# A change to a kernel

A Trainium2 kernel in raw Bass. Each change is traced through the code before it is run; then its result is given, and at the end why.

## The inputs

From the reference program:

~~~python
D_MODEL = 1024
BATCH = 1
SEQ = 256
DEPTH = 1
CHUNK = 64
N_META = 16
N_HEADS = 8
HEAD_DIM = 64
V_HEAD_DIM = 2 * HEAD_DIM
ATT_QK = N_HEADS * 2 * HEAD_DIM
ATT_V = N_HEADS * V_HEAD_DIM
CONV_CH = D_MODEL
CONV_K = 31
D_FF = 2816
FFN_CONV_K = 3
QB = 128
NEG_INF = -1e30
IN_COLS = 2 * ATT_QK + ATT_V + 2 * CONV_CH + 2 * D_MODEL
N_MEM = 256
EPS = 1e-6
NEG = -1e30
A_HEADS = 16
A_HEAD_DIM = 64
A_WIDTH = A_HEADS * A_HEAD_DIM
MOBA_BLOCK = 256
MOBA_TOPK = 3
MOBA_Q_CHUNK = 32
ROPE_THETA = 10000.0
B_HEADS = 8
B_KEY_DIM = 128
B_VAL_DIM = D_MODEL // B_HEADS
B_KEY_WIDTH = B_HEADS * B_KEY_DIM
B_VAL_WIDTH = B_HEADS * B_VAL_DIM
HGRN_CHUNK = 64
X_HEADS = 4
X_HEAD_DIM = D_MODEL // X_HEADS
FFN_HIDDEN = ((8 * D_MODEL + 3 * 256 - 1) // (3 * 256)) * 256
IN_WIDTHS = (A_WIDTH, A_WIDTH, A_WIDTH, B_KEY_WIDTH, B_KEY_WIDTH, B_VAL_WIDTH, B_VAL_WIDTH, D_MODEL, D_MODEL)
IN_WIDTH = A_WIDTH * 3 + B_KEY_WIDTH * 2 + B_VAL_WIDTH * 2 + D_MODEL * 2
def setup_inputs(seed=0):
    out = dict(first_inputs(seed))
    for name, value in second_inputs(seed + 1).items():
        if name != "x":
            out[name + "_2"] = value
    return out
def setup_inputs(seed=0):
    import zlib
    import numpy as np
    out = dict(_drawn_inputs(seed))
    spreads = {}
    factors = {'lambda_k1': 3.355,
     'lambda_q2': 3.542,
     'conv_dw_b': 3.691,
     'conv_ln_b': 6.857,
     'ffn_dw_b': 3.499,
     'norm_mix_g_2': 5.071,
     'hgrn_lb_logits_2': 3.103,
     'hgrn_norm_g_2': 8.0,
     'norm_x_g_2': 8.0,
     'norm_mem_g_2': 8.0,
     'norm_ffn_g_2': 16.42,
     'final_norm_g_2': 7.768}
    for name, (base, spread) in spreads.items():
        noise = np.random.default_rng([zlib.crc32(name.encode()), seed]).standard_normal(out[name].shape)
        drawn = base * np.exp(spread * noise) if base else spread * noise
        out[name] = __import__('jax').numpy.asarray(drawn.astype(out[name].dtype))
    for name, factor in factors.items():
        out[name] = (out[name] * factor).astype(out[name].dtype)
    return out
~~~

## The kernel

This version passes the check below. Parts that the changes do not touch are left out, as marked.

~~~python
from contextlib import ExitStack
import concourse.bass as bass
from concourse import mybir
F32 = mybir.dt.float32
F32R = mybir.dt.float32r
I32 = mybir.dt.int32
ALU = mybir.AluOpType
ACT = mybir.ActivationFunctionType
AX = mybir.AxisListType.X
P = 128
D = 1024
KB = D // P
# ... lines 13 to 17 left out
TQ = T1 - Q0
HEADS = 8
# ... lines 20 to 35 left out
TABLE = [
# ... lines 37 to 40 left out
    ("inv_freq", 1), ("eps6", 1), ("eps5", 1), ("causal", P), ("level_masks", len(LEVELS) * P),
# ... lines 42 to 48 left out
PHASES = [
    ("heads1", 4, (0, 1, 2, 3, 0, 1, 2, 3), (2,) * 8),
    ("mem_v", 1, (0, 1, 2, 3), (2,) * 4),
# ... lines 52 to 69 left out
SPLIT = ("heads1", "mem_v", "up1", "up1_end", "down1", "down1_end", "forget", "heads2", "mix_out2", "cross_q", "up2", "up2_end", "down2", "down2_end")
# ... lines 71 to 74 left out
BANKS = {"heads1": (0, 1, 2) * 5 + (1,), "mem_v": (0, 1, 2, 0, 1, 2, 0, 1), "heads2": (0, 1) * 8}
CONV_BANK = 3
# ... lines 77 to 111 left out
    def before(self, phase, i, t):
        _, _, _, used, _, _, _, banks = self.at[phase]
        b = banks[t]
        return i * banks.count(b) + (1 + used[b] + banks[:t].count(b))
STREAM = Stream()
CREDITED = ("tile_read", "bank_full", "bank_read", "probs_ready", "level_ready", "decay_ready", "conv_ready", "act_ready")
# ... lines 118 to 126 left out
BODY[('vector', 'heads1')] = {'bank_full4': 4, 'dve_step': 79, 'bank_read4': 4, 'bank_full6': 4, 'conv_ready': 2}
# ... lines 128 to 134 left out
class Tally:
    def __init__(self, engine):
        self.engine, self.base, self.inside, self.i, self.body = engine, {}, {}, None, {}
    def before(self, sem, k=1):
        v = self.now(sem)
        (self.base if self.i is None else self.inside)[sem.name] = \
            (self.base if self.i is None else self.inside).get(sem.name, 0 if self.i is not None else credit(sem.name)) + k
        return v
    def next(self, sem, k=1):
        self.before(sem, k)
        return self.now(sem)
    def now(self, sem, but=0):
        v = self.base.get(sem.name, credit(sem.name)) - but
        if self.i is not None:
# ... lines 149 to 163 left out
def blocks_kernel(nc, a):
    ctx = ExitStack()
    with ctx:
# ... lines 167 to 178 left out
        xT = sb("xT", [P, KB, T1])
        sq = sb("sq", [P, KB, T1])
        k_mem = sb("k_mem", [P, KB, SEQ])
        v_mem = sb("v_mem", [P, 2, D])
        glu = sb("glu", [P, KB, TAPS - 1 + T1])
        conv = sb("conv", [P, KB, TQ])
        branch = sb("branch", [P, 3 * KB, TQ])
# ... lines 186 to 188 left out
        root = sb("root", [P, T1])
# ... lines 190 to 192 left out
        x_high = rounded("x_high", [P, KB, T1], "xT")
        x_low = rounded("x_low", [P, KB, TQ], "glu")
        act_high = rounded("act_high", [P, FT, SEQ], "act")
        act_low = rounded("act_low", [P, FT, TQ], "branch")
# ... lines 197 to 200 left out
        ps = ctx.enter_context(nc.psum_tensor("ps", [P, 8, 512], F32))
# ... lines 202 to 215 left out
        qT = carve(work, 0, 2, TQ)
# ... lines 217 to 225 left out
        qM = carve(work, 4598, HEADS, LEAD)
        kM = carve(work, 4614, HEADS, META)
        sM = carve(work, 0, 2 * HEADS, META)
        aM = carve(work, 256, HEADS, META)
        aMT = carve(work, 384, HEADS, LEAD)
# ... lines 231 to 234 left out
        att_root = carve(actf, 2048, 2, 4 * TQ)
        vM = carve(actf, 4608, D)
        bT = conv_f = conv[:, :, :].rearrange("p a b -> p (a b)")
        bT = carve(conv_f, 0, HEADS, SEQ)
        gluf = glu[:, :, :].rearrange("p a b -> p (a b)")
        kh = carve(gluf, 0, HEADS, SEQ)
        attf = branch[:, :, :].rearrange("p a b -> p (a b)")[:, 2 * KB * TQ:3 * KB * TQ]
# ... lines 242 to 245 left out
        sqf = sq[:, :, :].rearrange("p a b -> p (a b)")
# ... lines 247 to 284 left out
        bank_full = {b: sem(f"bank_full{b}") for b in range(2, 8)}
        bank_read = {b: sem(f"bank_read{b}") for b in range(2, 8)}
        dve_step, act_step, pool_step = sem("dve_step"), sem("act_step"), sem("pool_step")
        consts_ready = sem("consts_ready")
        squared, rooted, normed = sem("squared"), sem("rooted"), sem("normed")
        max_ready, probs_ready = sem("max_ready"), sem("probs_ready")
        kv_ready = sem("kv_ready")
        conv_ready = sem("conv_ready")
        meta_shift, meta_exp, meta_probs, meta_T, meta_done = (sem(n) for n in ("meta_shift", "meta_exp", "meta_probs", "meta_T", "meta_done"))
        att_gated = sem("att_gated")
        centered, conv_root, conv_scaled, conv_act = (sem(n) for n in ("centered", "conv_root", "conv_scaled", "conv_act"))
# ... lines 296 to 319 left out
        def _(sp):
            for k in range(0, KB, 2):
                sp.dma_start(res[:, k:k + 2, :], a["h_in"][:, k:k + 2, :]).then_inc(res_in, 16)
            for s in [*tile_read, *bank_full.values(), *bank_read.values(), probs_ready, level_ready, decay_ready, conv_ready, *act_ready]:
                sp.sem_inc(s, 1)
            last = [[] for _ in range(RING)]
            def load(phase, i, c, free):
                first, _, _, _, _, slots, _, _ = STREAM.at[phase]
                for sem_, value in free:
                    sp.wait_ge(sem_, value)
                sp.dma_start(ring[:, slots[c], :], a["weights"][i * len(slots) + (first + c)]).then_inc(landed[slots[c]], 16)
# ... lines 331 to 356 left out
            sp.dma_start(a["out"], xT[:, :, 0:SEQ]).then_inc(out_sent, 16)
            sp.wait_ge(out_sent, 16)
        @block.tensor
        def _(pe):
            n = Tally("tensor")
            def tile(phase, i, t, moving, width, ready=None):
# ... lines 363 to 367 left out
                for k in range(KB):
                    if ready is not None and t == 0:
                        pe.wait_ge(ready[0], ready[1] + k)
# ... lines 371 to 373 left out
            def by_token(phase, i, t, first, src, extra=None):
# ... lines 375 to 379 left out
                if extra:
                    for k in range(KB):
                        pe.matmul(ps[0:extra, b, CW:2 * CW], src(k, 0, extra), ring[:, slot, k * CW:(k + 1) * CW],
                                  start=k == 0, stop=k == KB - 1)
                for k in range(KB):
                    mm = pe.matmul(ps[:, b, 0:CW], src(k, first, P), ring[:, slot, k * CW:(k + 1) * CW],
                                   start=k == 0, stop=k == KB - 1)
                mm.then_inc(tile_done, 1)
            def channel_sum(bank, src, width, ready, order=tuple(range(KB))):
                hold(pe, bank_read[bank], n.now(bank_read[bank]))
                for k in order:
                    pe.wait_ge(ready, n.next(ready))
                    mm = pe.matmul(ps[:, bank, 0:width], ones, src[:, k, 0:width], start=k == order[0], stop=k == order[-1])
                mm.then_inc(bank_full[bank], 1)
            def norm_sum(width, src=sq):
                hold(pe, rooted, n.before(rooted))
                channel_sum(4, src, width, squared)
# ... lines 397 to 433 left out
            def split_chunk(phase, i, c, width, first=None, x_low=x_low):
                high, low = weight_parts(phase, c)
                banks = [STREAM.bank(phase, 2 * c + e) for e in range(2)]
                def products(es, w, x, begin=False, end=False, ready=None):
                    for k in range(KB):
                        if ready:
                            pe.wait_ge(ready, first + k + 1)
# ... lines 441 to 445 left out
                if first is not None:
# ... lines 447 to 449 left out
                    products((0, 1), high, x_high, begin=True, ready=x_high_ready)
                    wait_low(phase, i, c)
                    products((0, 1), low, x_high)
                    products((0, 1), high, x_low, end=True, ready=x_low_ready)
# ... lines 454 to 484 left out
            with pe.Fori(0, 4) as i:
                n.enter("heads1", i)
                def proj(t):
                    if t in (0, 1, 10, 11, 12, 13):
                        split_tile("heads1", i, t, x_high, x_low1, TQ, Q0)
                    elif t in (4, 5):
                        split_by_token("heads1", i, t, META + P * (t % 2), x_high, x_low1, extra=t == 5)
                    elif t < 10:
                        split_tile("heads1", i, t, x_high, x_low1, T1)
                    else:
                        pe.wait_ge(x_low_ready, 2 * KB)
                        split_tile("heads1", i, t, mem_high, mem_low, SEQ)
                for t in range(6):
                    proj(t)
                pe.wait_ge(kv_ready, n.next(kv_ready))
                scores1(0)
                for u in range(3):
                    proj(6 + 2 * u)
                    proj(7 + 2 * u)
                    if u >= 1:
                        values1(u - 1)
                    turn1(u)
                    scores1(u + 1)
                proj(12)
                proj(13)
                values1(2)
                turn1(3)
                proj(14)
                values1(3)
                proj(15)
                n.leave(4)
            for j in range(2 * HEADS):
                m, h = j // HEADS, j % HEADS
                if j == 0:
                    hold(pe, bank_read[4], n.now(bank_read[4]))
                mm = pe.matmul(ps[0:LEAD, 4 + m, h * META:(h + 1) * META], qM[HD * m:HD * m + HD, h, :],
                               kM[HD * m:HD * m + HD, h, :], start=True, stop=True)
            mm.then_inc(bank_full[4], 1)
            def mem_v(t):
                split_by_token("mem_v", 0, t, P * (t % 2), mem_high, mem_low)
            mem_v(0)
            mem_v(1)
            mem_v(2)
            mem_v(3)
            pe.wait_ge(meta_probs, 1)
            hold(pe, bank_read[6], n.now(bank_read[6]))
            for h in range(HEADS):
                mm = pe.transpose(ps[0:META, 6, LEAD * h:LEAD * h + LEAD], aM[0:LEAD, h, :], ident[0:LEAD, 0:LEAD])
            mm.then_inc(bank_full[6], 1)
            mem_v(4)
            pe.wait_ge(meta_T, 1)
            hold(pe, bank_read[7], n.before(bank_read[7]))
            for h in range(HEADS):
# ... lines 538 to 556 stand in the diff
                tile("mix_out1", 0, t, lambda k: xT[:, k, 0:TQ], TQ, ready=(mixed, 1))
            norm_sum(TQ)
            def ffn(up, down, width, count):
                split_chunk(up, 0, 0, width, first=INPUTS["ffn" + up[-1]] * KB)
                for c in range(1, 4):
                    split_chunk(up, 0, c, width)
                with pe.Fori(1, 5) as i:
                    for c in range(4):
                        split_chunk(up, i, c, width)
                for c in range(2):
                    split_chunk(up + "_end", 0, c, width)
                def chunk(phase, i, c, first, last):
                    high, low = weight_parts(phase, c)
                    kb = i * 8 + 2 * c if phase == down else 16 + 2 * c
                    pe.wait_ge(hidden_low, (count - 1) * FT + kb + 2)
                    pe.wait_ge(split_high, STREAM.split(phase, i, c) * 2)
                    for step_, (w, x) in enumerate(((high, act_high), (high, act_low), (low, act_high))):
                        if step_ == 2:
                            wait_low(phase, i, c)
                        for kk in range(2):
                            for t in range(KB):
                                mm = pe.matmul(ps[:, DOWN_BANK + t // 2, t % 2 * SEQ:(t % 2 + 1) * SEQ],
                                               w[:, kk * D + t * P:kk * D + t * P + P], x[:, kb + kk, 0:SEQ],
                                               start=first and step_ == 0 and kk == 0 and t % 2 == 0,
                                               stop=last and step_ == 2 and kk == 1, skip_group_check=True)
                                if last and step_ == 2 and kk == 1 and t % 2 == 1:
                                    mm.then_inc(tile_done, 1)
                    if not last:
                        mm.then_inc(tile_done, 1)
                for c in range(4):
                    chunk(down, 0, c, c == 0, False)
                for c in range(4):
                    chunk(down, 1, c, False, False)
                for c in range(3):
                    chunk(down + "_end", 0, c, False, c == 2)
                norm_sum(SEQ)
            ffn("up1", "down1", TQ, 1)
            norm_sum(SEQ)
            split_chunk("forget", 0, 0, SEQ, first=INPUTS["mix2"] * KB, x_low=x_low2)
            for c in range(1, 4):
                split_chunk("forget", 0, c, SEQ, x_low=x_low2)
            def rotate(i, src, t):
                hold(pe, bank_read[2], n.before(bank_read[2]))
                for b in range(2):
                    pe.wait_ge(tile_read[b], STREAM.before("heads2", i, t + b) + 1)
                pe.matmul(ps[:, 2, :], col("rotate", 0, P), src[:, :, :].rearrange("p a b -> p (a b)"),
                          start=True, stop=True).then_inc(bank_full[2], 1)
            def scores2(j):
# ... lines 605 to 710 left out
            for t in range(4):
                tile("branch_a", 0, t, lambda k: ya[:, k, :], SEQ, ready=(bank_read[6], ya_first + 1))
            head_sums(lambda j: sq[:, j, 0:SEQ], SEQ, squared)
            for t in range(4, 8):
                tile("branch_a", 0, t, lambda k: ya[:, k, :], SEQ)
                if t == 5:
                    head_sums(lambda j: sq[:, 4 + j, 0:SEQ], SEQ, squared)
            for t in range(8):
                tile("branch_b", 0, t, lambda k: oh[:, k, :], SEQ, ready=(hgrn_ready, 1))
            split_chunk("mix_out2", 0, 0, SEQ, first=INPUTS["mixed2"] * KB)
# ... lines 721 to 750 left out
            for h in range(4):
                split_chunk("cross_q", 0, h, SEQ, first=INPUTS["cross"] * KB if h == 0 else None)
# ... lines 753 to 768 left out
        def _(sc):
            n = Tally("scalar")
            def act_fn(out, src, fn, sem_, **kw):
                ins = sc.activation(out, src, fn, **kw)
                ins.then_inc(sem_, 1)
                n.before(sem_)
                return ins
            def copy_tile(phase, i, t, out, src, scale=1.0, fn=ACT.Copy):
                b = STREAM.bank(phase, t)
                sc.wait_ge(tile_done, STREAM.done(phase, i, t))
                sc.activation(out, src, fn, scale=scale).then_inc(tile_read[b], 1)
            def root_of_mean(bank, width, count, eps, out, sem_):
                sc.wait_ge(bank_full[bank], n.next(bank_full[bank]))
                sc.activation(out, ps[:, bank, 0:width], ACT.Sqrt, bias=col(eps), scale=1.0 / count).then_inc(sem_, 1)
            def high_parts(phase, i, c, free):
                slot, p = STREAM.at[phase][5][c % len(STREAM.at[phase][5])], STREAM.parity(phase, c)
                sc.wait_ge(landed[slot], STREAM.landed(phase, i, c))
                if free is not None:
# ... lines 787 to 790 left out
            def x_high_parts(dst, src, width, first):
                for k in range(KB):
                    sc.wait_ge(normed, first + k + 1)
                    sc.activation(dst[:, k, 0:width], src[:, k, 0:width], ACT.Copy).then_inc(x_high_ready, 1)
# ... lines 795 to 798 left out
            for k in range(KB):
                act_fn(sq[:, k, :], res[:, k, :], ACT.Square, squared)
            root_of_mean(4, T1, D, "eps6", root[:, :], rooted)
            sc.wait_ge(mem_in, 16)
            for k in range(KB):
                act_fn(k_mem[:, k, :], mem[:, k, :], ACT.Square, squared)
            x_high_parts(x_high, sq, T1, NORMS["mix1"] * KB)
            high_parts("heads1", 0, 0, None)
            high_parts("heads1", 0, 1, None)
            root_of_mean(4, SEQ, D, "eps6", root[:, 0:SEQ], rooted)
# ... lines 809 to 829 left out
            with sc.Fori(0, 4) as i:
# ... lines 831 to 838 left out
                for t in (0, 1):
                    copy_tile("heads1", i, t, qT[:, t, :], ps[:, STREAM.bank("heads1", t), 0:TQ], HD ** -0.5)
# ... lines 841 to 858 left out
                tanh1(6, tanh_b[:, 0, :])
                tanh1(7, tanh_b[:, 1, :])
                ahead1(3)
                turned1(0)
                exps1(1)
                ahead1(4)
                output1(i, 0)
                turned1(1)
                exps1(2)
                tanh1(10, gates[:, i * 2, :])
                tanh1(11, gates[:, i * 2 + 1, :])
                ahead1(5)
                output1(i, 1)
                turned1(2)
                exps1(3)
                tanh1(12, gates[:, i * 2 + KB, :])
                tanh1(13, gates[:, i * 2 + KB + 1, :])
                ahead1(6)
                output1(i, 2)
                turned1(3)
                copy_tile("heads1", i, 14, k_mem[:, i * 2, :], ps[:, STREAM.bank("heads1", 14), 0:SEQ])
                output1(i, 3)
                copy_tile("heads1", i, 15, k_mem[:, i * 2 + 1, :], ps[:, STREAM.bank("heads1", 15), 0:SEQ])
                ahead1(7)
                n.leave(4)
            sc.dma_start(pos_i, a["positions"]).then_inc(pos_in, 16)
            sc.wait_ge(meta_shift, 2)
            sc.activation(sM[0:LEAD, :, :], sM[0:LEAD, :, :], ACT.Exp).then_inc(meta_exp, 1)
            def mem_v(t):
                copy_tile("mem_v", 0, t, v_mem[:, t % 2, t // 2 * CW:(t // 2 + 1) * CW],
                          ps[:, STREAM.bank("mem_v", t), 0:CW])
                if t in (1, 3):
                    high_parts("mem_v", 0, t // 2 + 2, STREAM.done("mem_v", 0, t))
            mem_v(0)
            mem_v(1)
            mem_v(2)
            mem_v(3)
            sc.wait_ge(bank_full[6], n.next(bank_full[6]))
            sc.activation(aMT[0:META, :, :], ps[0:META, 6, 0:LEAD * HEADS].rearrange("p (h q) -> p h q", q=LEAD),
                          ACT.Copy).then_inc(meta_T, 1)
            mem_v(4)
            sc.wait_ge(bank_full[7], n.next(bank_full[7]))
            sc.activation(att[:, :, 0:LEAD], ps[:, 7, 0:LEAD * HEADS].rearrange("p (h q) -> p h q", q=LEAD),
                          ACT.Copy).then_inc(bank_read[7], 1)
            sc.wait_ge(bank_read[7], 1 + 4 * 4 + 1)
            for h in range(HEADS):
                act_fn(sq[:, h, 0:TQ], att[:, h, :], ACT.Square, squared)
# ... lines 906 to 923 stand in the diff
            def down_high(down, between=None):
                free = [STREAM.done(down, d // 4, d % 4) for d in range(8)] + [STREAM.done(down + "_end", 0, 0)]
                for d in range(9):
                    if d + 2 < 8:
                        high_parts(down, (d + 2) // 4, (d + 2) % 4, free[d])
                    else:
                        high_parts(down + "_end", 0, d + 2 - 8, free[d])
                    if between and d == 2:
                        between()
            def squares_of_sum(phase, src, then=None):
                for t in range(KB + 1):
                    for name, c, at, _ in splits_between(phase, then):
                        if t == at:
                            high_parts(name, 0, c, STREAM.done(phase, 0, t - 1))
                    if t < KB:
                        b = STREAM.bank(phase, t)
                        sc.wait_ge(tile_read[b], STREAM.before(phase, 0, t) + 1)
                        act_fn(sq[:, t, 0:src(t).shape[-1]], src(t), ACT.Square, squared)
            squares_of_sum("mix_out1", lambda t: res[:, t, Q0:T1], "up1")
            root_of_mean(4, TQ, D, "eps6", root[:, 0:TQ], rooted)
            x_high_parts(x_high, sq, TQ, NORMS["ffn1"] * KB)
            def ahead(phase, i, c, up):
                free = STREAM.done(phase, i, 2 * c + 1)
                if phase == up:
                    high_parts(up, i, c + 2, free)
                else:
                    high_parts("down" + up[-1], 0, c, free)
            def ffn_taps(up, weights):
                def group(phase, i, j, g):
                    hold(sc, act_ready[g % 2], n.before(act_ready[g % 2], 2))
                    for e in range(4):
                        t = 4 * (g % 2) * (phase == up) + e
                        w = j + e if e < 2 else j + (FT + e - 2)
                        bk = STREAM.bank(phase, t)
                        sc.wait_ge(tile_done, STREAM.done(phase, i, t))
                        act_fn(taps[:, 4 * (g % 2) + e, :], ps[:, bk, 0:SEQ], ACT.Identity, tap0,
                               scale=table[:, bass.ds(w * 3 + AT["ffn_dw_w"], 1)] if not isinstance(w, int) else col("ffn_dw_w", 3 * w),
                               bias=table[:, bass.ds(w + AT["ffn_dw_b"], 1)] if not isinstance(w, int) else col("ffn_dw_b", w))
                        if e == 1:
                            for x in range(2):
                                tx = 4 * (g % 2) * (phase == up) + x
                                sc.wait_ge(tile_read[STREAM.bank(phase, tx)], STREAM.before(phase, i, tx) + 1)
                                act_fn(silu_g[:, 2 * (g % 2) + x, :], taps[:, 4 * (g % 2) + x, :], ACT.Silu, gate_act)
                        if e % 2 == 1:
                            ahead(phase, i, t // 2, up)
                return group
            group = ffn_taps("up1", None)
# ... lines 971 to 976 left out
            def squares_after_down(down, src):
                for t in range(KB):
                    sc.wait_ge(tile_read[t // 2], STREAM.before(down + "_end", 0, t // 2) + 1)
                    act_fn(sq[:, t, 0:SEQ], src(t), ACT.Square, squared)
# ... lines 981 to 989 left out
            root_of_mean(4, SEQ, D, "eps6", root[:, 0:SEQ], rooted)
            for k in range(KB):
                sc.wait_ge(normed, NORMS["final1"] * KB + k + 1)
                act_fn(sq[:, k, 0:SEQ], res2[:, k, :], ACT.Square, squared)
            root_of_mean(4, SEQ, D, "eps6", root[:, 0:SEQ], rooted)
            x_high_parts(x_high, sq, SEQ, NORMS["mix2"] * KB)
# ... lines 996 to 1034 left out
            sc.wait_ge(cum_ready, HEADS)
            with sc.Fori(0, 4) as i:
# ... lines 1037 to 1051 left out
                copy2(2, iN[:, 0, :])
                copy2(3, iN[:, 1, :])
                ahead2(1)
                head_keys(i, 0)
                head_keys(i, 1)
                decay(2)
                decay(3)
                hold(sc, bank_full[4], n.before(bank_full[4], 4))
                copy2(4, q_r[:, 0, :], scale=HD ** -0.5)
                copy2(5, q_r[:, 1, :], scale=HD ** -0.5)
                ahead2(2)
                decay(4)
                decay(5)
                copy2(6, k_r[:, 0, :])
                copy2(7, k_r[:, 1, :])
                ahead2(3)
                decay(6)
                cross_decay(i, 0)
                hold(sc, bank_full[6], n.now(bank_full[6]))
                copy2(8, vA[:, 0, :])
                copy2(9, vA[:, 1, :])
                exps2(0)
                ahead2(4)
                decay(7)
                decay(8)
                hgrn_output(i, 0)
                copy2(10, gates[:, i * 2, 0:SEQ], fn=ACT.Tanh, scale=0.5)
                turned2()
                exps2(1)
                for x in range(9, 13):
                    decay(x)
                copy2(11, gates[:, i * 2 + 1, 0:SEQ], fn=ACT.Tanh, scale=0.5)
                turned2()
                exps2(2)
                ahead2(5)
                decay(13)
                cross_decay(i, 1)
                copy2(12, gates[:, i * 2 + KB, 0:SEQ], fn=ACT.Tanh, scale=0.5)
                output2(i, 0)
                turned2()
                exps2(3)
                copy2(13, gates[:, i * 2 + KB + 1, 0:SEQ], fn=ACT.Tanh, scale=0.5)
                turned2()
                ahead2(6)
                tanh2(14, tanh_o[:, 0, :], tanh_ready)
                hgrn_output(i, 1)
                output2(i, 1)
# ... lines 1099 to 1105 stand in the diff
                for j in range(4):
                    root_of_mean(4 + j, SEQ, P, "eps6", head_root[:, g, j * SEQ:(j + 1) * SEQ], bank_read[4 + j])
            for sem_ in split_low:
                sc.wait_ge(sem_, STREAM.split("heads2", 3, 9))
            for t in range(KB):
                if t in (4, 6):
                    high_parts("mix_out2", 0, t // 2 - 2, STREAM.done("branch_b", 0, t - 1))
                sc.wait_ge(mixed, KB + t + 1)
                sc.activation(x_high[:, t, 0:SEQ], sq[:, t, 0:SEQ], ACT.Copy).then_inc(x_high_ready, 1)
            squares_of_sum("mix_out2", lambda t: res2[:, t, :], "cross_q")
            root_of_mean(4, SEQ, D, "eps6", root[:, 0:SEQ], rooted)
            x_high_parts(x_high, sq, SEQ, NORMS["cross"] * KB)
            def exps_x(h):
                sc.wait_ge(max_ready, n.next(max_ready))
                for blk in range(2):
                    ins = sc.activation(pX[:, blk, :], ps[:, 4, blk * SEQ:(blk + 1) * SEQ], ACT.Exp,
                                        bias=nmax[:, blk:blk + 1], accum_out=rsum[:, blk:blk + 1])
                ins.then_inc(bank_read[4], 1)
            def turned_x(h):
                sc.wait_ge(bank_full[5], n.next(bank_full[5]))
                hold(sc, bank_full[6], n.now(bank_full[6]))
                sc.activation(pXT.rearrange("p a b -> p (a b)"), ps[:, 5, :], ACT.Copy).then_inc(bank_read[5], 1)
            def output_x(h):
                sc.wait_ge(bank_full[6], n.next(bank_full[6]))
                sc.activation(oX[:, 2 * h:2 * h + 2, :], ps[:, 6, :].rearrange("p (e t) -> p e t", t=SEQ), ACT.Copy)\
                  .then_inc(bank_read[6], 1)
            def query_x(h):
                for t in (2 * h, 2 * h + 1):
                    copy_tile("cross_q", 0, t, qX[:, t, :], ps[:, STREAM.bank("cross_q", t), 0:SEQ], SEQ ** -0.5)
                if h < 2:
                    high_parts("cross_q", 0, h + 2, STREAM.done("cross_q", 0, 2 * h + 1))
            query_x(0)
            query_x(1)
            exps_x(0)
            query_x(2)
            turned_x(0)
            exps_x(1)
            output_x(0)
            query_x(3)
            turned_x(1)
            exps_x(2)
            output_x(1)
            turned_x(2)
            exps_x(3)
            output_x(2)
            turned_x(3)
            output_x(3)
            n.next(bank_full[4], 4)
            squares_of_sum("cross_out", lambda t: res2[:, t, :], "up2")
            root_of_mean(4, SEQ, D, "eps6", root[:, 0:SEQ], rooted)
            x_high_parts(x_high, sq, SEQ, NORMS["ffn2"] * KB)
# ... lines 1157 to 1172 left out
            root_of_mean(4, SEQ, D, "eps6", root[:, 0:SEQ], rooted)
        @block.vector
        def _(ve):
# ... lines 1176 to 1179 left out
            def norm(width, src, dst, weight, roots):
                ve.wait_ge(rooted, roots)
                step(ve.reciprocal(rinv[:, 0:width], root[:, 0:width]))
                for k in range(KB):
                    ve.scalar_tensor_tensor(dst(k), src(k), col(weight, k), rinv[:, 0:width], ALU.mult, ALU.mult)\
                      .then_inc(normed, 1)
            def x_low_parts(dst, src, high, width, name):
                for k in range(KB):
                    ve.wait_ge(x_high_ready, INPUTS[name] * KB + k + 1)
                    ve.tensor_tensor(dst[:, k, 0:width], src[:, k, 0:width], high[:, k, 0:width].bitcast(F32), ALU.subtract)\
# ... lines 1190 to 1192 left out
            norm(T1, lambda k: res[:, k, :], lambda k: sq[:, k, :], "norm_mix_w", 1)
            x_low_parts(x_low1, sq, x_high, T1, "mix1")
# ... lines 1195 to 1206 left out
            step(ve.tensor_scalar(neg_lam, neg_lam, -LAMBDA_INIT, None, ALU.add))
# ... lines 1208 to 1212 left out
            def combine1(u):
# ... lines 1214 to 1219 left out
                ve.scalar_tensor_tensor(a1[:, 0:width], ps[:, 5, 0:width], coef[:, 0:1], a1[:, 0:width],
                                        ALU.mult, ALU.add).then_inc(probs_ready, 1)
            def glu1(i, h):
# ... lines 1223 to 1225 left out
                ve.scalar_tensor_tensor(glu[:, i * 2 + h, TAPS - 1:TAPS - 1 + T1], tanh_b[:, h, :], 1.0,
                                        ps[:, b, 0:T1], ALU.add, ALU.mult).then_inc(tile_read[b], 1)
            def pair(j):
                return slice(j, j + 2) if isinstance(j, int) else bass.ds(j, 2)
            def conv_lead(j):
# ... lines 1231 to 1236 left out
                step(ve.tensor_tensor(conv[:, pair(j), 0:LEAD], lead_s, spread(bias, LEAD), ALU.add))
            def conv_taps(j, first, end):
                for k in range(first, end):
                    for h in range(2):
                        w = col("conv_dw_w", (j + h) * TAPS + k)
                        u = glu[:, j + h, META + k:META + k + SEQ]
                        acc = ps[:, CONV_BANK, h * SEQ:(h + 1) * SEQ]
                        if k == 0:
                            hold(ve, conv_ready, n.now(conv_ready))
                            ve.tensor_scalar(acc, u, w, col("conv_dw_b", j + h), ALU.mult, ALU.add)\
                              .then_inc(dve_step, 1)
                            n.before(dve_step)
                        elif k < TAPS - 1:
                            ve.wait_ge(dve_step, n.now(dve_step, 1))
                            ve.scalar_tensor_tensor(acc, u, w, acc, ALU.mult, ALU.add).then_inc(dve_step, 1)
                            n.before(dve_step)
                        else:
                            ve.wait_ge(dve_step, n.now(dve_step, 1 - h))
                            ve.scalar_tensor_tensor(conv[:, j + h, LEAD:TQ], u, w, acc, ALU.mult, ALU.add)\
                              .then_inc(conv_ready, 1)
                if end == TAPS:
                    n.before(conv_ready, 2)
            def pair1(i, earlier):
                if earlier is not None:
                    conv_taps(earlier, 13, 25)
                maxima1(0)
                if earlier is not None:
                    conv_taps(earlier, 25, 27)
                combine1(0)
                if earlier is not None:
                    conv_taps(earlier, 27, 29)
                maxima1(1)
                if earlier is not None:
                    conv_taps(earlier, 29, TAPS)
                combine1(1)
                glu1(i, 0)
                glu1(i, 1)
                maxima1(2)
                ve.wait_ge(tile_read[STREAM.bank("heads1", 9)], STREAM.before("heads1", i, 9) + 1)
                conv_lead(i * 2)
                combine1(2)
                conv_taps(i * 2, 0, 4)
                maxima1(3)
                conv_taps(i * 2, 4, 6)
                combine1(3)
                conv_taps(i * 2, 6, 13)
            n.next(bank_full[4], 2)
            pair1(0, None)
            with ve.Fori(0, 3) as i:
                n.enter("heads1", i)
                pair1(i + 1, i * 2)
                n.leave(3)
            ve.wait_ge(bank_full[4], n.next(bank_full[4]))
            for m in range(2):
                s_m = ps[0:LEAD, 4 + m, 0:HEADS * META].rearrange("p (h k) -> p h k", k=META)
                top = m_max[:, m * HEADS:(m + 1) * HEADS]
                step(ve.tensor_reduce(top, s_m, AX, ALU.max))
                ve.tensor_tensor(sM[0:LEAD, m * HEADS:(m + 1) * HEADS, :], s_m, spread(top, META), ALU.subtract)\
                  .then_inc(meta_shift, 1)
            conv_taps(6, 13, 18)
            ve.wait_ge(meta_exp, 1)
            step(ve.reduce_sum(m_sum, sM[0:LEAD, :, :], AX))
            step(ve.reciprocal(m_sum, m_sum))
            step(ve.tensor_tensor(sM[0:LEAD, :, :], sM[0:LEAD, :, :], spread(m_sum, META), ALU.mult))
# ... lines 1301 to 1309 stand in the diff
                r_g = att_root[:, g, :]
                step(ve.reciprocal(r_g, r_g))
# ... lines 1312 to 1326 stand in the diff
                  .then_inc(tile_read[b], 1)
                ve.wait_ge(tile_read[b], STREAM.before("conv_out", 0, t) + 1)
                ve.tensor_tensor(xT[:, t, 0:TQ], xT[:, t, 0:TQ], att[:, t, :], ALU.add).then_inc(mixed, 1)
            def add_tiles(phase, dst, width, then=None):
                for t in range(KB + 1):
                    for name, c, _, at in splits_between(phase, then):
                        if t == at:
                            low_half(ve, name, 0, c, 0)
                    if t < KB:
                        b = STREAM.bank(phase, t)
                        ve.wait_ge(tile_done, STREAM.done(phase, 0, t))
                        ve.scalar_tensor_tensor(dst(t), ps[:, b, 0:width], HALF[phase], dst(t), ALU.mult, ALU.add)\
                          .then_inc(tile_read[b], 1)
            HALF = {"mix_out1": 0.5, "mix_out2": 0.5, "cross_out": 1.0}
            def low_v(phase, i, c):
                low_half(ve, phase, i, c, 0)
            def down_low(down, between=None):
                for d in range(2, 8):
                    low_v(down, d // 4, d % 4)
                    if between and d == 3:
                        between()
                for d in range(3):
                    low_v(down + "_end", 0, d)
            add_tiles("mix_out1", lambda t: res[:, t, Q0:T1], TQ, "up1")
            norm(TQ, lambda k: res[:, k, Q0:T1], lambda k: sq[:, k, 0:TQ], "norm_ffn_w", 3)
            x_low_parts(x_low, sq, x_high, TQ, "ffn1")
            def behind(phase, i, c, up):
                if phase == up:
                    low_v(up, i, c + 2)
                else:
                    low_v("down" + up[-1], 0, c)
            def group1(phase, i, j, g):
                for e in range(4):
                    t = 4 * (g % 2) * (phase == "up1") + e
                    w = j + e if e < 2 else j + (FT + e - 2)
                    b = STREAM.bank(phase, t)
                    acc = taps[:, 4 * (g % 2) + e, :]
                    def tap(k):
                        return table[:, bass.ds(w * 3 + (AT["ffn_dw_w"] + k), 1)] if not isinstance(w, int) else \
                            col("ffn_dw_w", 3 * w + k)
                    ve.wait_ge(tap0, n.next(tap0))
                    step(ve.scalar_tensor_tensor(acc, ps[:, b, 1:SEQ + 1], tap(1), acc, ALU.mult, ALU.add))
                    ve.scalar_tensor_tensor(acc, ps[:, b, 2:SEQ + 2], tap(2), acc, ALU.mult, ALU.add)\
                      .then_inc(tile_read[b], 1)
                    if e >= 2:
                        ve.wait_ge(tile_read[b], STREAM.before(phase, i, t) + 1)
                        ve.wait_ge(gate_act, n.next(gate_act))
                        ve.tensor_tensor(branch[:, j + (e - 2), 0:SEQ], silu_g[:, 2 * (g % 2) + e - 2, :], acc, ALU.mult)\
# ... lines 1375 to 1383 left out
            def add_down(down, dst):
                for b in range(4):
                    ve.wait_ge(tile_done, STREAM.done(down + "_end", 0, 2 + b))
                    ve.tensor_tensor(dst(b), ps[:, DOWN_BANK + b, :].rearrange("p (t s) -> p t s", s=SEQ), dst(b), ALU.add)\
                      .then_inc(tile_read[b], 1)
            def tables1():
# ... lines 1390 to 1393 left out
                step(ve.tensor_scalar(turns, ang, 0.15915494309189535, MAGIC, ALU.mult, ALU.add))
                step(ve.tensor_scalar(turns, turns, -MAGIC, None, ALU.add))
                for part in TWO_PI:
                    step(ve.scalar_tensor_tensor(ang, turns, -part, ang, ALU.mult, ALU.add))
                ve.tensor_scalar(sin, ang, -PI_IN, PI_IN, ALU.max, ALU.min).then_inc(angle_ready, 1)
                step(ve.tensor_scalar(ang, ang, 1.5707963267948966, None, ALU.add))
                step(ve.tensor_scalar(over, ang, 3.141592653589793, -6.283185307179586, ALU.is_gt, ALU.mult))
                step(ve.tensor_tensor(ang, ang, over, ALU.add))
# ... lines 1402 to 1407 left out
                step(ve.tensor_tensor(lb_t[:, 16:24], lb_t[:, 0:8], lb_t[:, 8:16], ALU.add))
                step(ve.reciprocal(lb_t[:, 16:24], lb_t[:, 16:24]))
                step(ve.tensor_tensor(lb, lb_t[:, 0:8], lb_t[:, 16:24], ALU.mult))
                step(ve.tensor_scalar(one_lb, lb, -1.0, 1.0, ALU.mult, ALU.add))
# ... lines 1412 to 1416 left out
            norm(SEQ, lambda k: res2[:, k, :], lambda k: sq[:, k, 0:SEQ], "norm_mix_g_2", 5)
            ve.wait_ge(split_low[1], STREAM.split("down1_end", 0, 0))
            x_low_parts(x_low2, sq, x_high, SEQ, "mix2")
            low_v("forget", 0, 1)
            for t in range(KB):
                b = STREAM.bank("forget", t)
                ve.wait_ge(tile_read[b], STREAM.before("forget", 0, t) + 1)
                step(ve.tensor_scalar(bT[:, t, :], bT[:, t, :], one_lb[:, t:t + 1], lb[:, t:t + 1], ALU.mult, ALU.add))
                step(ve.tensor_scalar(kh[:, t, :], bT[:, t, :], -KEY_SCALE, KEY_SCALE, ALU.mult, ALU.add))
# ... lines 1426 to 1429 left out
            with ve.Fori(0, HEADS) as i:
                n.enter("cumulate", i)
                for half in range(2):
                    part = bT[:, i, half * P:half * P + P]
                    ins = ve.tensor_tensor_scan(part, ones, part, 0.0, ALU.mult, ALU.add)
                ins.then_inc(cum_ready, 1)
                n.leave(HEADS)
# ... lines 1437 to 1476 left out
            def rope2(x, bank):
# ... lines 1478 to 1481 left out
                ve.tensor_tensor(x, x, rope_t, ALU.add).then_inc(bank_read[bank], 1)
            def maxima2(j):
                ve.wait_ge(bank_full[4], n.next(bank_full[4]))
                blocks = ps[:, 4, 0:4 * P].rearrange("p (a b) -> p a b", b=P)[:, 0:3:2, :]
                step(ve.tensor_tensor(blocks, blocks, col("causal", 0, P).rearrange("p (o b) -> p o b", o=1).to_broadcast([P, 2, P]),
                                      ALU.add))
# ... lines 1488 to 1494 left out
            def silu2(i, t, x, tanh, out):
                b = STREAM.bank("heads2", t)
                ve.wait_ge(tanh_ready, n.next(tanh_ready))
                ve.scalar_tensor_tensor(out, tanh, 1.0, ps[:, b, 0:SEQ], ALU.add, ALU.mult).then_inc(tile_read[b], 1)
# ... lines 1499 to 1550 left out
            def gate_a(ts):
                for t in ts:
                    b = STREAM.bank("branch_a", t)
                    ve.wait_ge(tile_done, STREAM.done("branch_a", 0, t))
                    ve.scalar_tensor_tensor(xT[:, t, 0:SEQ], gates[:, t, 0:SEQ], 1.0, ps[:, b, 0:SEQ], ALU.add, ALU.mult)\
# ... lines 1556 to 1567 left out
            def low_mixed(t):
                ve.wait_ge(x_high_ready, INPUTS["mixed2"] * KB + t + 1)
                ve.tensor_tensor(x_low[:, t, 0:SEQ], sq[:, t, 0:SEQ], x_high[:, t, 0:SEQ].bitcast(F32), ALU.subtract)\
                  .then_inc(x_low_ready, 1)
            for t in range(KB):
                b = STREAM.bank("branch_b", t)
                ve.wait_ge(tile_done, STREAM.done("branch_b", 0, t))
                ve.scalar_tensor_tensor(branch_t[:, t % 2, :], gates[:, KB + t, 0:SEQ], 1.0, ps[:, b, 0:SEQ], ALU.add, ALU.mult)\
                  .then_inc(tile_read[b], 1)
                ve.wait_ge(tile_read[b], STREAM.before("branch_b", 0, t) + 1)
                ve.tensor_tensor(sq[:, t, 0:SEQ], xT[:, t, 0:SEQ], branch_t[:, t % 2, :], ALU.add).then_inc(mixed, 1)
# ... lines 1579 to 1584 left out
            norm(SEQ, lambda k: res2[:, k, :], lambda k: sq[:, k, 0:SEQ], "norm_x_g_2", 6)
            x_low_parts(x_low, sq, x_high, SEQ, "cross")
# ... lines 1587 to 1599 left out
            norm(SEQ, lambda k: res2[:, k, :], lambda k: sq[:, k, 0:SEQ], "norm_ffn_g_2", 7)
            x_low_parts(x_low, sq, x_high, SEQ, "ffn2")
# ... lines 1602 to 1619 left out
            norm(SEQ, lambda k: res2[:, k, :], lambda k: xT[:, k, 0:SEQ], "final_norm_g_2", 8)
        @block.gpsimd
        def _(gp):
# ... lines 1623 to 1664 left out
            for c in range(4):
                both("mem_v", 0, c)
# ... lines 1667 to 1671 left out
            gp.wait_ge(cum_ready, HEADS)
# ... lines 1673 to 1701 left out
def kernel(**inputs):
# ... lines 1703 to 1706 left out
    every = list(range(0, D, CW))
    w1, w2 = x["w_in"][0], x["w_in_2"][0]
    stream = []
    for i in range(4):
        stream += chunks_of(w1, [s * D + i * CW for s in (0, 1, 2, 4, 3, 5, 6)])
        stream += chunks_of(x["wkv_x_2"][0], [i * CW])
    stream += chunks_of(x["wkv_x_2"][0], [D + c for c in every])
    stream += chunks_of(x["w_conv_out"][0], every) + chunks_of(x["w_out"][0], every)
    def ffn(up, down):
        for j in range(0, FF, CW):
            stream.extend(chunks_of(up, [j, FF + j]))
        v = down.reshape(FT // 2, 2, P, D)
        stream.extend(v[c].transpose(1, 0, 2).reshape(P, -1) for c in range(FT // 2))
    ffn(x["w_up"][0], x["w_down"][0])
    stream += chunks_of(w2, [4 * D + c for c in every])
    for i in range(4):
        stream += chunks_of(w2, [s * D + i * CW for s in (3, 5, 0, 1, 2, 7, 8, 6)])
# ... lines 1724 to 1746 left out
    put("eps5", 1e-5)
# ... lines 1748 to 1771 left out
    return y.transpose(1, 0, 2).reshape(D, SEQ).T[None]
~~~

## The check

Each version is built for the chip and then run in the instruction-level simulator with its race detector on. The run must end, and the outputs must be finite and agree with the reference within bounds. A version can fail by a data race, a semaphore race, a deadlock, NaN or inf, wrong values, a read of memory that it has not written, or a refusal by the build. The simulator fills memory that was never written with NaN and refuses most reads of bytes that still belong to an earlier tile.

## Change 1, to the kernel above

~~~diff
--- before.py
+++ after.py
@@ -538,19 +538,22 @@
                 mm = pe.matmul(ps[:, 7, LEAD * h:LEAD * h + LEAD], vM[0:META, h * P:h * P + P], aMT[0:META, h, :],
                                start=True, stop=True)
             mm.then_inc(bank_full[7], 1)
-            mem_v(5)
-            def head_sums(src, width, ready):
+            def head_sums(src, width, ready, first=None):
                 for b in range(4, 8):
                     hold(pe, bank_read[b], n.before(bank_read[b]))
-                    pe.wait_ge(ready, n.next(ready))
+                    pe.wait_ge(ready, n.next(ready) if first is None else first + b - 3)
                     pe.matmul(ps[:, b, 0:width], ones, src(b - 4), start=True, stop=True).then_inc(bank_full[b], 1)
-            head_sums(lambda j: sq[:, j, 0:TQ], TQ, squared)
+            pe.wait_ge(conv_ready, 1 + KB)
+            channel_sum(CONV_BANK, conv, TQ, conv_ready)
+            mem_v(5)
+            att_first = n.before(squared, HEADS)
+            head_sums(lambda j: sq[:, j, 0:TQ], TQ, squared, att_first)
+            pe.wait_ge(centered, KB)
+            channel_sum(CONV_BANK, xT, TQ, squared)
+            n.before(bank_read[CONV_BANK])
             mem_v(6)
-            head_sums(lambda j: sq[:, 4 + j, 0:TQ], TQ, squared)
-            channel_sum(4, conv, TQ, conv_ready)
+            head_sums(lambda j: sq[:, 4 + j, 0:TQ], TQ, squared, att_first + 4)
             mem_v(7)
-            channel_sum(5, sq, TQ, squared)
-            n.before(bank_read[5])
             for t in range(8):
                 tile("conv_out", 0, t, lambda k: conv[:, k, :], TQ, ready=(conv_act, 1))
             for t in range(8):
@@ -906,18 +909,19 @@
                 if h == 3:
                     mem_v(5)
             n.next(bank_full[4])
+            n.next(bank_full[CONV_BANK])
+            for k in range(KB):
+                sc.wait_ge(centered, k + 1)
+                act_fn(xT[:, k, 0:TQ], conv[:, k, :], ACT.Square, squared)
             for j in range(4):
                 root_of_mean(4 + j, TQ, P, "eps6", att_root[:, 0, j * TQ:(j + 1) * TQ], bank_read[4 + j])
+            root_of_mean(CONV_BANK, TQ, D, "eps5", root[:, 0:TQ], bank_read[CONV_BANK])
             mem_v(6)
             for j in range(4):
                 root_of_mean(4 + j, TQ, P, "eps6", att_root[:, 1, j * TQ:(j + 1) * TQ], bank_read[4 + j])
-            mem_v(7)
             for k in range(KB):
-                sc.wait_ge(centered, k + 1)
-                act_fn(sq[:, k, 0:TQ], conv[:, k, :], ACT.Square, squared)
-            n.next(bank_full[4])
-            root_of_mean(5, TQ, D, "eps5", root[:, 0:TQ], bank_read[5])
-            for k in range(KB):
+                if k == 4:
+                    mem_v(7)
                 sc.wait_ge(conv_scaled, k + 1)
                 sc.activation(conv[:, k, :], conv[:, k, :], ACT.Silu, scale=col("conv_ln_w", k),
                               bias=col("conv_ln_b", k)).then_inc(conv_act, 1)
@@ -1099,7 +1103,7 @@
                 tanh2(15, tanh_o[:, 1, :], tanh_ready)
                 ahead2(7)
                 n.leave(4)
-            sc.wait_ge(bank_read[3], 1 + 2 * HEADS)
+            sc.wait_ge(bank_read[3], 1 + 1 + 2 * HEADS)
             for h in range(HEADS):
                 act_fn(sq[:, h, 0:SEQ], oh[:, h, :], ACT.Square, squared)
             for g in range(2):
@@ -1301,9 +1305,10 @@
             ve.scalar_tensor_tensor(aM[0:LEAD, :, :], sM[0:LEAD, HEADS:, :], neg_lam[0:LEAD, :], sM[0:LEAD, 0:HEADS, :],
                                     ALU.mult, ALU.add).then_inc(meta_probs, 1)
             conv_taps(6, 18, TAPS)
-            ve.wait_ge(bank_full[4], n.next(bank_full[4], 3))
+            n.next(bank_full[4], 2)
+            ve.wait_ge(bank_full[CONV_BANK], n.next(bank_full[CONV_BANK]))
             for k in range(KB):
-                ve.scalar_tensor_tensor(conv[:, k, :], ps[:, 4, 0:TQ], -1.0 / D, conv[:, k, :], ALU.mult, ALU.add)\
+                ve.scalar_tensor_tensor(conv[:, k, :], ps[:, CONV_BANK, 0:TQ], -1.0 / D, conv[:, k, :], ALU.mult, ALU.add)\
                   .then_inc(centered, 1)
             def gate_heads(g):
                 heads = att[:, 4 * g:4 * g + 4, :].rearrange("p h t -> p (h t)")
@@ -1312,15 +1317,18 @@
                 step(ve.scalar_tensor_tensor(heads, heads, sub_w, r_g, ALU.mult, ALU.mult))
                 ve.scalar_tensor_tensor(heads, gates[:, 4 * g:4 * g + 4, :].rearrange("p h t -> p (h t)"), 1.0, heads,
                                         ALU.add, ALU.mult).then_inc(att_gated, 1)
-            ve.wait_ge(bank_read[7], 1 + 4 * 4 + 1 + 2)
-            gate_heads(0)
-            ve.wait_ge(bank_read[5], 1 + 2 + 1)
+            n.next(bank_full[CONV_BANK])
+            ve.wait_ge(bank_read[CONV_BANK], n.next(bank_read[CONV_BANK]))
             step(ve.reciprocal(rinv[:, 0:TQ], root[:, 0:TQ]))
             for k in range(KB):
                 ve.tensor_tensor(conv[:, k, :], conv[:, k, :], rinv[:, 0:TQ], ALU.mult).then_inc(conv_scaled, 1)
-            gate_heads(1)
-            ve.wait_ge(att_gated, 2)
+            ve.wait_ge(bank_read[7], 1 + 4 * 4 + 1 + 1)
+            gate_heads(0)
             for t in range(KB):
+                if t == 3:
+                    ve.wait_ge(bank_read[7], 1 + 4 * 4 + 1 + 2)
+                    gate_heads(1)
+                ve.wait_ge(att_gated, t // 4 + 1)
                 b = STREAM.bank("conv_out", t)
                 ve.wait_ge(tile_done, STREAM.done("conv_out", 0, t))
                 ve.scalar_tensor_tensor(xT[:, t, 0:TQ], gates[:, KB + t, :], 1.0, ps[:, b, 0:TQ], ALU.add, ALU.mult)\
~~~

### Trace

1. The hunks in diff order.
- PE: `head_sums` gains `first`. The conv sum moves from bank 4 to `CONV_BANK` (3), ahead of `mem_v(5)`. The conv square sum moves from bank 5 over `sq` to bank 3 over `xT`. The `n.before(bank_read[5])` becomes `n.before(bank_read[3])`.
- ACT: conv squares go to `xT`, ahead of the head roots. The eps5 root reads bank 3 and increments `bank_read[3]`. `mem_v(7)` moves into the Silu loop at k=4.
- ACT, after heads2: the constant on `bank_read[3]` grows by 1.
- DVE: centering reads bank 3; `bank_full[4]` is advanced by 2 instead of 3.
- DVE: `rinv` and scaling come before `gate_heads(0)`; `gate_heads(1)` moves to t=3 of the conv_out loop; wait constants change.

2. First write to bank 3. Could the PE overwrite the DVE's tap accumulator? `acc = ps[:, CONV_BANK, ...]` is last read by the k=30 tap, which increments `conv_ready` once per channel block. Four pairs of two give 8, and with the credit of 1 the total is 9. The PE executes `pe.wait_ge(conv_ready, 1 + KB)`, which is 9, before the first matmul. Both halves of the last pair are then finished, so no DVE access to bank 3 overlaps. The waits inside `channel_sum` are 2 to 9 and already met. `hold(..., n.now(bank_read[3]))` asks for the credit, 1. mem_v and heads1 tiles use banks 0 to 2 only. This closes. The sum sets `start=k == order[0]`, so stale PSUM bits do not matter; the Trainium skill's PSUM page says that first flag clears the bits over the bank.

3. Centering. `bank_full[3]` starts at credit 1 and the sum makes it 2. DVE `n.next(bank_full[CONV_BANK])` waits for 2, then updates `conv` in place; the increment sits on the PE's last matmul, after all eight reads of `conv`. `centered` runs 1 to 8. The second PE sum waits `centered >= 8`, so all DVE reads of bank 3 precede the rewrite. The unchanged `n.now(bank_read[3])` of 1 is harmless because `centered` carries that dependency.

4. `xT` as scratch: does `x_high`, which is declared over "xT", still have readers? Its heads1 readers are PE matmuls of four trips. ACT writes `xT[:, k]` only after `centered >= k+1`, which follows a bank 3 matmul issued after all of heads1; the PE's matmuls complete in program order by the skill's TensorE page. The remaining `mem_v` tiles read `mem_high`/`mem_low`. Their declarations are left out, but heads1 t=14 and 15 use them in the same trip loop in which other tiles use `x_high`, so they cannot share its bytes. The columns written and summed are both 0:TQ for all eight k, so nothing unwritten is read.

5. The `squared` count. Let S be the tally at `att_first`. Eight are reserved at once, so head sums wait S+1 to S+4, and later S+5 to S+8. The second conv sum takes S+9 to S+16. ACT issues eight att squares and then eight conv squares, in exactly that order. When the PE waits for S+9, the scalar has already passed its att squares without needing any later PE work except `mem_v(5)`, which the PE issued earlier. Total remains 16, so later `norm_sum` values are unchanged.

6. Second bank 3 use. The sum makes `bank_full[3]` 3. ACT first discards one with `n.next`, then `root_of_mean` waits 3. The root write increments `bank_read[3]` to 2. DVE advances its own `bank_full[3]` tally and waits `n.next(bank_read[3])`, 2, before reading `root`. The DVE then scales `conv` in place; ACT's reads of `conv` finished before `squared` reached S+16, which the root depends on. This closes the in-place overwrite.

7. Cycle check.
- PE: conv sum, mem_v(5), head sums 0, second conv sum, mem_v(6), head sums 1, mem_v(7), conv_out.
- ACT: att squares with mem_v(5) at h=3, conv squares, roots of group 0, root 3, mem_v(6), roots of group 1, Silu 0 to 3, mem_v(7), Silu 4 to 7.
- DVE: remaining taps, centering, scaling, `gate_heads(0)`, conv_out.

mem_v(5) waits on the PE for conv taps, which need nothing from ACT past `meta_exp`. Its bank 2 was freed by mem_v(2). mem_v(6) takes bank 0, freed by mem_v(3); head sums 1 wait for group 0's `bank_read`, incremented before ACT reaches mem_v(6). mem_v(7) takes bank 1, freed by mem_v(4). Silu 0 to 3 wait on scaling, which does not depend on mem_v(7). No cycle remains.

8. Gating. `bank_read[7]` is 1 + 16 + 1 = 18 after the meta copy, 19 after group 0's last root, 20 after group 1's. `gate_heads(0)` waits 19. Does group 1 gating come too late for its use? At t=3 the DVE waits 20, and ACT reaches that root without any conv_out tile. `att_gated >= t // 4 + 1` asks 1 for t=0..3 and 2 for t=4..7, while group 1 is issued at t=3. The heads match `att[:, t]`.

9. `xT` and `sq` afterwards. conv_out's DVE write to `xT[:, t]` waits `tile_done`, which follows the PE's scratch reads in program order. If conv_out uses bank 3, its first tile waits `conv_act`, which follows `conv_scaled` and so the root's read of bank 3. `sq` is next overwritten by mix_out1 squares, after head sums 1.

10. Later counts. Bank 4 loses one fill; the vector skips 2 and the scalar drops one `n.next`, both consistent. Bank 5 loses one fill and one read, with the paired PE and ACT tallies removed. Bank 3 gains two fills and one read: the PE, ACT and DVE tallies take their share, and the fixed wait becomes 1 + 1 + 16 = 18. Literal constants for banks 3, 4 or 5 in omitted lines cannot be checked; the printed ones agree.

11. Operand check: ACT writes fp32 `xT` in SBUF, and the PE reads it as an ordinary fp32 moving operand, as mix_out1 does.

12. Forecast: the riskiest new access is ACT's scratch write over `x_high`'s bytes, closed by `sc.wait_ge(centered, k + 1)`, and next the rewrite of bank 3, closed by `pe.wait_ge(centered, KB)`. The semaphore values agree on every printed path, so a pass is expected, with omitted literal counts as the remaining doubt.

Verdict before the run: it passes the check (chance of passing: 85 in 100).

### Result

The version passed the check. It also gave the right result on a Trainium2 chip.

## Why change 1 passed

A near version failed with a data race:

~~~text
PsumBankConflict: PSUM bank conflict (core 0): PE WRITE(ps) and the earlier DVE READ(ps) both use PSUM bank 3, partitions 0-31, and nothing orders them: the earlier instruction is DVE instruction #427 and engine PE is only synchronized with DVE instructions through #420.
[cut]
~~~

From that version to this one:

~~~diff
--- before.py
+++ after.py
@@ -549,4 +549,5 @@
             att_first = n.before(squared, HEADS)
             head_sums(lambda j: sq[:, j, 0:TQ], TQ, squared, att_first)
+            pe.wait_ge(centered, KB)
             channel_sum(CONV_BANK, xT, TQ, squared)
             n.before(bank_read[CONV_BANK])
~~~

The place most easily broken is the second use of bank 3. The first `channel_sum(CONV_BANK, conv, TQ, conv_ready)` leaves a sum there, and eight vector instructions read `ps[:, CONV_BANK, 0:TQ]` while centering. Then `channel_sum(CONV_BANK, xT, TQ, squared)` rewrites the same bank.

Its own waits are too weak. The hold on `bank_read[3]` asks only for the credit, since nothing increments that semaphore between the two sums. The first `squared` wait shows only that ACT made its k=0 square, hence that `centered` reached 1. The PE could start while centering steps 2 to 8 still read the bank. `pe.wait_ge(centered, KB)` closes this: all eight reads are complete before the write.

The near version differs by that line alone. Its message reports a PE write against DVE instruction #427 on bank 3, with PE synchronized through #420. Eight consecutive instructions run from #420 to #427, so these are very likely the first and last centering steps; the message does not name them.

The deciding rule, in the message and on the Trainium skill's PSUM page, is that two engines must not use one bank and quadrant unordered. The previous kernel put the second sum in bank 5, so that sum did not rewrite bank 4, which the centering reads.

The trace in hindsight. Step 3 decided it: it says that the second PE sum waits `centered >= 8`, so all DVE reads of bank 3 precede the rewrite, and it rightly treats the `bank_read[3]` hold of 1 as no protection. It did not spell out that the `squared` wait alone would prove just the first centering step.

Recounted and correct: `conv_ready` 9, `bank_full[3]` 2 then 3, `bank_read[7]` 18, 19, 20, and the fixed wait of 18. Step 12 put the `xT` scratch first and the bank 3 rewrite second; the near run concerns the latter.

Step 4 rested partly on unprinted declarations of `mem_high` and `mem_low`, and step 10 on unprinted literal counts. The pass settles both for the check; the correct chip result agrees.

To carry over. When a change reuses one PSUM bank for a second sum whose inputs are produced step by step from readers of the first, check that the PE waits for the last reader, because a wait on the first input proves only the first read.
